# A change to a kernel

A Trainium2 kernel in Tile. Each change is traced through the code before it is run; then its result is given, and at the end why.

## The inputs

From the reference program:

~~~python
D_MODEL = 1024
BATCH = 1
SEQ = 256
DEPTH = 1
SB_HEADS = 8
SB_HEAD_DIM = 64
MLA_HEADS = 8
QK_NOPE_DIM = 64
QK_ROPE_DIM = 32
V_HEAD_DIM = 64
Q_LORA_RANK = 256
KV_LORA_RANK = 128
SB_WIDTH = SB_HEADS * SB_HEAD_DIM
MLA_WIDTH = MLA_HEADS * V_HEAD_DIM
D_MIX = SB_WIDTH + MLA_WIDTH
IN_COLS = 3 * SB_WIDTH + Q_LORA_RANK + KV_LORA_RANK + QK_ROPE_DIM
D_FF = 2816
CONV_WIDTH = 3
PLE_DIM = 256
Q_BLOCK = 128
ROPE_THETA = 10000.0
NORM_EPS = 1e-6
MAX_POS_OFFSET = 4096
CHUNK = 64
D_MIX_2 = D_MODEL
C_CONV = D_MIX_2 // 4
CONV_WIDTH_2 = 31
N_HEADS = 8
HEAD_DIM = 64
D_ATT = N_HEADS * HEAD_DIM
D_Q_LAT = 256
D_KV_LAT = 128
IDX_HEADS = 8
IDX_DIM = 64
TOPK_MAX = 256
C_POOL = D_MIX_2 // 4
POOL_WINDOWS = (2, 4, 8, 16)
POOL_GROUP = C_POOL // 4
N_GROUPS = 4
EXPERTS_PER_GROUP = 8
N_EXPERTS = N_GROUPS * EXPERTS_PER_GROUP
D_EXPERT = 512
MOE_BLOCK = 128
EPS = 1e-6
IN_SPLITS = (C_CONV, C_CONV, D_Q_LAT, D_KV_LAT, IDX_HEADS * IDX_DIM, IDX_DIM, IDX_HEADS, C_POOL)
def setup_inputs(seed=0):
    out = dict(first_inputs(seed))
    for name, value in second_inputs(seed + 1).items():
        if name != "x":
            out[name + "_2"] = value
    return out
def setup_inputs(seed=0):
    import zlib
    import numpy as np
    out = dict(_drawn_inputs(seed))
    spreads = {}
    factors = {'conv_b': 6.183,
     'g_ple_gate': 5.526,
     'b_ple_gate': 8.0,
     'norm1_g_2': 8.0,
     'conv_b_2': 52.749,
     'conv_ln_g_2': 8.0,
     'conv_ln_b_2': 50.986,
     'q_norm_g_2': 8.0,
     'kv_norm_g_2': 8.0,
     'w_uq_2': 3.159,
     'w_uk_2': 3.061,
     'pool_scale_2': 5.623,
     'norm2_g_2': 5.33,
     'router_g_b_2': 8.0,
     'router_e_b_2': 8.0}
    for name, (base, spread) in spreads.items():
        noise = np.random.default_rng([zlib.crc32(name.encode()), seed]).standard_normal(out[name].shape)
        drawn = base * np.exp(spread * noise) if base else spread * noise
        out[name] = __import__('jax').numpy.asarray(drawn.astype(out[name].dtype))
    for name, factor in factors.items():
        out[name] = (out[name] * factor).astype(out[name].dtype)
    return out
~~~

## The kernel

This version passes the check below. Parts that the changes do not touch are left out, as marked.

~~~python
import math
from contextlib import ExitStack
import numpy as np
import concourse.bass as bass
import concourse.tile as tile
from concourse import mybir
from concourse._compat import with_exitstack
F32 = mybir.dt.float32
F32R = mybir.dt.float32r
BF16 = mybir.dt.bfloat16
I32 = mybir.dt.int32
AF = mybir.ActivationFunctionType
# ... lines 13 to 16 left out
P = 128
D = 1024
KC = D // P
SEQ = 256
NB = SEQ // P
# ... lines 22 to 34 left out
def block_pair_kernel(ctx, tc, A, out, dbg=None):
    nc = tc.nc
    V, S, G, T = nc.vector, nc.scalar, nc.gpsimd, nc.tensor
    ctx.enter_context(tc.manual_schedule(engines={PE}))
    def pool(name, bufs=1, stack=ctx, **kw):
        return stack.enter_context(tc.tile_pool(name=name, bufs=bufs, **kw))
    cp = pool("const")
    psp = pool("ps", 8, space=PSUM)
    xp = pool("xp")
    sm = pool("sm", 4)
# ... lines 45 to 53 stand in the diff
    tabled = {"set": None, "users": []}
    def act_set(name):
        ins = S.preload_act_table_set(name).ins
        for u in tabled["users"]:
            tc.add_manual_dep(ins, u.name, NOSYNC, reason="table set")
        tabled["set"], tabled["users"] = ins, []
    def act(dst, src, func, **kw):
        ins = S.activation(dst, src, func, **kw).ins
        if func not in ANY_SET:
            tc.add_manual_dep(ins, tabled["set"].name, NOSYNC, reason="table set")
            tabled["users"].append(ins)
    TB = [slice(b * P, (b + 1) * P) for b in range(NB)]
    def bank(name):
        return psp.tile([P, 512], F32, tag="b", name=name)
    def tmp(name, cols=D, dt=F32):
        return tp.tile([P, D], dt, tag="t", name=name)[:, :cols]
    def small(name, cols=1, dt=F32):
        return sm.tile([P, cols], dt, tag=f"s{cols}", name=name)
    def load(dst, src):
        return nc.sync.dma_start(dst, src)
    def rows_of(src, n, parts=P, off=0):
        return bass.AP(tensor=src.tensor, offset=src.offset + off, ap=[[0, parts], [1, n]])
    def bct(name):
        return bcp.tile([P, D], F32, tag="bc", name=name)
    def row_bc(src, n=D, name="bc"):
        t = bct(name)
# ... lines 80 to 82 left out
        if dbg is not None and name in dbg:
# ... lines 84 to 90 left out
    G.iota(jp, pattern=[[1, P]], base=0, channel_multiplier=-1)
    ident = cp.tile([P, P], F32, name="ident")
    V.tensor_scalar(ident, jp, 0.0, None, op0=ALU.is_equal)
# ... lines 94 to 104 left out
    V.tensor_scalar(cbias, jp, 0.0, NEG, op0=ALU.is_gt, op1=ALU.mult)
    def rsq(ms, name, cols=1):
# ... lines 107 to 114 left out
    def meansq(src, n, name):
        ss = small(f"ss_{name}")
        cols = src.shape[-1]
# ... lines 118 to 120 left out
    def evac_split(dst, src):
        S.copy(dst[0], src)
        V.tensor_sub(dst[1], src, dst[0].bitcast(F32))
    def pair_tile(name):
        return (ap_.tile([P, KC, SEQ], F32R, tag="ah", name=name + "_h"),
                ap_.tile([P, KC, SEQ], F32R, tag="al", name=name + "_l"))
    def norm_y(xb, gain, name, add=None, dst=None):
        r = rsq([meansq(xb[:, h], D, f"{name}{i}") for i, h in enumerate(H2)], name)
        y = dst if dst is not None else tmp(f"y_{name}")
        for h in H2:
# ... lines 131 to 134 left out
            if add is not None:
                V.tensor_add(y[:, h], y[:, h], add[:, h])
        return y
    def to_T(y, dst, b, name):
        for q in range(2):
            pt = bank(f"pt_{name}_{q}")
            for i in range(4):
                T.transpose(pt[:, i * P:(i + 1) * P], y[:, (4 * q + i) * P:(4 * q + i + 1) * P], ident)
            evac_split([d[:, 4 * q:4 * q + 4, TB[b]] for d in dst], pt.rearrange("p (c t) -> p c t", c=4))
    def mm3(o, l, r, start, stop):
        T.matmul(o, l[0], r[0], start=start, stop=False, skip_group_check=True)
        T.matmul(o, l[0], r[1], start=False, stop=False, skip_group_check=True)
        T.matmul(o, l[1], r[0], start=False, stop=stop, skip_group_check=True)
# ... lines 148 to 155 stand in the diff
                v = v.rearrange("p (a b c) -> p a b c", a=shape[0], b=shape[1])
            vs.append(v)
        if gain is None:
            S.copy(vs[0], raw)
            V.tensor_sub(vs[1], raw, vs[0].bitcast(F32))
        else:
            act(vs[0], raw, AF.Copy, scale=gain)
# ... lines 163 to 169 stand in the diff
        return v
    def raw_rows(w2d, r0, nr, name):
        n = w2d.shape[1]
        v = raw_tile(name)[:, :nr * n].rearrange("p (k n) -> p k n", k=nr)
        load(v, w2d[r0 * P:(r0 + nr) * P, :].rearrange("(k p) n -> p k n", p=P))
        return v
    def tok_unit(raw, n, outs, hT, name):
        half = [split(raw[:, 4 * q:4 * q + 4, :], f"{name}_{q}", (4, n)) for q in range(2)]
        for b in range(NB):
            for k in range(KC):
                mm3(outs[b], [t[:, k, TB[b]] for t in hT], [t[:, k % 4, :] for t in half[k // 4]], k == 0, k == KC - 1)
    def ch_unit(raw, o, hT, name, n=P):
        w = split(raw, name, (KC, n))
        for k in range(KC):
            mm3(o, [t[:, k, :] for t in w], [t[:, k, :] for t in hT], k == 0, k == KC - 1)
    def row_unit(w, l, accs, first, last):
        for n in range(2):
            mm3(accs[n], l, [t[:, H2[n]] for t in w], first, last)
# ... lines 188 to 191 left out
    at = ExitStack()
    atp = pool("att", 1, at)
    wk = pool("attw", 2, at)
    def w2k(n, name):
        return wk.tile([P, 512], F32, tag="w2k", name=name)[:, :n]
    def w1a(n, name):
        return wk.tile([P, SEQ], F32, tag="w1a", name=name, bufs=6)[:, :n]
# ... lines 199 to 202 left out
        raw = raw_cols(w_in, 256 * u, 256, f"r_qk{u}")
# ... lines 204 to 212 left out
        raw = raw_cols(w_in, 1024 + 256 * u, 256, f"r_v{u}")
# ... lines 214 to 221 left out
    for nm, n in (("g_grp_sb", 4), ("g_grp_mla", 4), ("conv_b_2", 2), ("conv_ln_g_2", 2), ("conv_ln_b_2", 2),
                  ("pool_scale_2", 2), ("c_2", 8), ("g_ple_gate", 8)):
# ... lines 224 to 228 left out
    pt = bank("pcols")
    T.transpose(pt[:, :P], rows, ident)
    cols = cp.tile([P, P], F32, name="cols")
    V.tensor_copy(cols, pt[:, :P])
    def cv(nm, i, ps=slice(0, P)):
        return cols[ps, col[nm] + i:col[nm] + i + 1]
# ... lines 235 to 241 left out
        for g_ in range(4):
# ... lines 243 to 245 left out
    def mod_tile(r, k):
        if k == 0:
            mbank[r] = bank(f"mod{r}")
        t_ = raw_tile(f"r_mod{r}{k}")
        load(t_, A["mod_w_2"][0, k * P:(k + 1) * P, 2048 * r:2048 * r + 2048])
        for g_ in range(4):
            T.matmul(mbank[r][32 * g_:32 * g_ + 32, :], cond[:, k:k + 1].to_broadcast([P, 32]),
                     t_[:, 512 * g_:512 * g_ + 512], start=(k == 0), stop=(k == KC - 1), skip_group_check=True)
        if k == KC - 1:
            V.tensor_add(mrow[:, r, :], mbank[r], mrow[:, r, :])
            if r != 1:
                nm, p0 = (A["norm1_g_2"], 64) if r == 0 else (A["norm2_g_2"], 0)
# ... lines 258 to 264 left out
        for _ in range(n):
            if mod_todo:
                mod_tile(*mod_todo.pop(0))
    def mod_bc(t_, r, g0, name):
        for i in range(2):
            g_ = g0 + i
            o = bank(f"mb_{name}{i}")
            T.matmul(o, ones[32 * g_:32 * g_ + 1, :], mrow[32 * g_:32 * g_ + 1, r, :], start=True, stop=True)
            S.copy(t_[:, H2[i]], o)
        return t_
# ... lines 275 to 289 left out
        V.tensor_scalar(n_, n_, MAGIC, None, op0=ALU.add)
        V.tensor_scalar(n_, n_, MAGIC, None, op0=ALU.subtract)
# ... lines 292 to 295 left out
        V.tensor_scalar(r_, r_, shift, math.pi, op0=ALU.add, op1=ALU.min)
# ... lines 297 to 311 left out
        G.affine_select(v, v, pattern=[[0, 2], [1, P]], compare_op=ALU.is_gt, fill=0.0, base=0, channel_multiplier=-1)
    zb, spt, aw, ob = {}, {}, {}, {}
    def sb_z(h):
        c, rs = h // 2, slice(64 * (h % 2), 64 * (h % 2) + 64)
# ... lines 316 to 318 left out
        t_ = wk.tile([P, 384], F32, tag="sbt", name=f"sbt{h}", bufs=5)
        act(t_, z[:, :384], AF.Abs)
        act(t_, t_, AF.Exp, scale=-1.0)
        act(t_, t_, AF.Ln, bias=1.0)
# ... lines 323 to 333 left out
    def sb_pv(h):
        c, rs = h // 2, slice(64 * (h % 2), 64 * (h % 2) + 64)
# ... lines 336 to 347 left out
    def sb_ss(c, ssg):
        for b in range(NB):
            T.matmul(ssg[:, b:b + 1], sb_sq[c][:, TB[b]], mean512, start=(c == 0 and b == 0), stop=(c == 3),
                     skip_group_check=True)
# ... lines 352 to 357 left out
        raw = raw_cols(w_in, 1536 + c0, n, f"r_lat{i}")
# ... lines 359 to 364 left out
    def lat_norm(b):
# ... lines 366 to 371 left out
        for i in range(1, 4):
            G.tensor_copy(ln[:, 384 + 32 * i:416 + 32 * i], ln[:, 384:416])
        lnt[b] = ln
    def lat_T(b):
        pt = bank(f"plat{b}")
        for i in range(4):
            T.transpose(pt[:, i * P:(i + 1) * P], lnt[b][:, i * P:(i + 1) * P], ident)
        evac_split([t[:, :, TB[b]] for t in qlT], pt[:, 0:256].rearrange("p (c t) -> p c t", c=2))
        evac_split([t[:, TB[b]] for t in kvT], pt[:, 256:384])
        V.tensor_copy(krT[:, TB[b]], pt[:, 384:])
    qnT = atp.tile([P, 4, SEQ], F32, name="qnT")
    qrT = atp.tile([P, 2, SEQ], F32, name="qrT")
    knT = atp.tile([P, 4, SEQ], F32, name="knT")
    vm = [atp.tile([P, 512], F32, name=f"vm{b}") for b in range(NB)]
    mw = {}
# ... lines 387 to 394 stand in the diff
            S.copy(hv, src[:, :, 0:64])
            V.tensor_sub(lv, src[:, :, 0:64], hv.bitcast(F32))
            for n in range(2):
                s4 = src[:, 4 * n:4 * n + 4, 64:96].rearrange("p (m r) d -> p r m d", r=2)
                hv, lv = [t[:, k, n * P:(n + 1) * P].rearrange("p (r m d) -> p r m d", r=2, m=2) for t in wqr]
                S.copy(hv, s4)
                V.tensor_sub(lv, s4, hv.bitcast(F32))
        mw["qn"], mw["qr"] = wqn, wqr
# ... lines 403 to 409 left out
    def mla_qr(b):
        o = bank(f"pqr{b}")
        for k in range(2):
            mm3(o[:, :256], [t[:, k, TB[b]] for t in qlT], [t[:, k, :] for t in mw["qr"]], k == 0, k == 1)
        qr = qrt[b] = w1a(256, f"qr{b}")
        rope(qr.rearrange("p (h d) -> p h d", d=ROPE), o[:, :256].rearrange("p (h d) -> p h d", d=ROPE), b, 8, f"q{b}")
    def mla_qrT(b):
        pt = bank(f"pqrT{b}")
        for n in range(2):
            T.transpose(pt[:, n * P:(n + 1) * P], qrt[b][:, n * P:(n + 1) * P], ident)
        V.tensor_copy(qrT[:, :, TB[b]], pt[:, :256].rearrange("p (n t) -> p n t", n=2))
# ... lines 421 to 433 left out
    def heads_of(i):
        par, m = i // 2, i % 2
# ... lines 436 to 439 left out
    def scores(b, q, k, name, rope_q=None, rope_k=None):
        n = (b + 1) * P
        ps_ = [bank(f"sc_{name}{i}") for i in range(4)]
        for h in range(8):
            par, c = h % 2, h // 2
            rs = slice(64 * par, 64 * par + 64)
            T.matmul(score_at(ps_, h, n), q[rs, c, TB[b]], k(rs, c, n), start=(c // 2 == 0), stop=(rope_q is None),
                     skip_group_check=True)
        if rope_q is not None:
            for h in range(8):
                par, c = h % 2, h // 2
                rs = slice(64 * par + 32 * (c % 2), 64 * par + 32 * (c % 2) + 32)
                T.matmul(score_at(ps_, h, n), rope_q[rs, c // 2, TB[b]], rope_k[rs, :n], start=False, stop=True,
                         skip_group_check=True)
        return ps_
    def es_tiles(b, name):
        return [tmp(f"{name}{i}").rearrange("p (h k) -> p h k", h=8 // (b + 1)) for i in range(b + 1)]
    def softmax(ps_, b, scale, bias, ess, name):
# ... lines 458 to 475 left out
        nm = small(f"nm_{name}", 8)
# ... lines 477 to 486 left out
    def att_T(ess, b, pts, name):
        for kb in range(b + 1):
            for g_ in range(2):
                pt = bank(f"ppt_{name}{kb}{g_}")
# ... lines 491 to 587 left out
        raw = raw_rows(w_o, 2 * u, 2, f"r_wo{u}")
# ... lines 589 to 614 left out
        raw = raw_rows(w_o, 2 * u, 2, f"r_wo{u}")
        wo += [wo_chunk(2 * u + j, raw[:, j, :]) for j in range(2)]
    def residual(xb, fh, gain, name):
        t_ = tmp(f"res_{name}")
        ms = [meansq(f, D, f"{name}{i}") for i, f in enumerate(fh)]
        for h, f in zip(H2, fh):
            V.tensor_mul(t_[:, h], f, gain[:, h])
        r = rsq(ms, name)
        for h in H2:
            V.scalar_tensor_tensor(xb[:, h], t_[:, h], r, xb[:, h], op0=ALU.mult, op1=ALU.add)
# ... lines 625 to 627 left out
    for b in range(NB):
        acc = [bank(f"mxb{b}{n}") for n in range(2)]
        for c in range(4, 8):
            row_unit(wo[c - 4], [t[:, c, TB[b]] for t in mixT], acc, c == 4, c == 7)
            if c == 5:
                rgm.append(mla_ss(sqs[b], b))
        r = rgm[b]
        m = mixA[b]
        for n in range(2):
            V.scalar_tensor_tensor(m[:, H2[n]], acc[n], r, m[:, H2[n]], op0=ALU.mult, op1=ALU.add)
        residual(x[b], [m[:, h] for h in H2], g_post, f"mix{b}")
        dump("x1", b, x[b])
        if b == 0:
            hF = pair_tile("hF")
            y0 = norm_y(x[0], g_ffn, "nf0")
    y1 = norm_y(x[1], g_ffn, "nf1")
    F(3)
    to_T(y0, hF, 0, "nf0")
# ... lines 646 to 652 stand in the diff
        pt = bank(f"pp{b}")
        for i in range(2):
            T.transpose(pt[:, i * P:(i + 1) * P], pb[:, i * P:(i + 1) * P], ident)
        evac_split([t[:, :, TB[b]] for t in plT], pt[:, :256].rearrange("p (c t) -> p c t", c=2))
    w_up = A["w_up"][0]
    w_down = A["w_down"][0]
    ft = ExitStack()
    fw = pool("ffn", 2, ft)
    fcols = fw.tile([P, 4, 44], F32, name="fcols", bufs=1)
    for i in range(2):
        rw_ = tmp(f"frows{i}", P)
        if i == 0:
            load(rw_[:88, :], A["conv_w"][0, 0:2].rearrange("k (c p) -> (k c) p", p=P))
        else:
            load(rw_[:44, :], A["conv_w"][0, 2:3].rearrange("k (c p) -> (k c) p", p=P))
            load(rw_[44:88, :], A["conv_b"].rearrange("o (c p) -> (o c) p", p=P))
        pt = bank(f"pf{i}")
        T.transpose(pt[:, :88], rw_[:88, :], ident[:88, :88])
        V.tensor_copy(fcols[:, 2 * i:2 * i + 2, :], pt[:, :88].rearrange("p (k c) -> p k c", k=2))
    act_set("gelu_apprx_tanh_and_others")
    down = [[bank(f"dn{b}{n}") for n in range(2)] for b in range(NB)]
    acts, wds = {}, {}
    def conv3(u, ch, name):
        t_ = fw.tile([P, SEQ], F32, tag="cv", name=f"cv_{name}", bufs=4)
        act(t_, u, AF.Identity, bias=fcols[:, 3, ch:ch + 1], scale=fcols[:, 2, ch:ch + 1])
# ... lines 678 to 688 left out
        G.tensor_tensor(a_, gt, vl, op=ALU.mult)
# ... lines 690 to 721 left out
    raw = raw_rows(A["w_ple"][0], 0, 2, "r_ple")
# ... lines 723 to 737 left out
    def gate_unit(k, b):
        if k not in wg:
            if k % 2 == 0:
                raw = raw_rows(A["w_ple_gate"][0], k, 2, f"r_pg{k}")
                wg["raw"] = raw
            wg[k] = split(wg["raw"][:, k % 2, :], f"w_pg{k}", (D,), gain=cv("g_ple_gate", k))
        row_unit(wg[k], [t[:, k, TB[b]] for t in hP], acc[b], k == 0, k == KC - 1)
    for k in range(KC + LAG):
        if k < KC:
# ... lines 747 to 751 left out
    hZ = pair_tile("hZ")
    G1 = mod_bc(bct("G1"), 0, 2, "G1")
    SH1 = None
    for b in range(NB):
        t_ = tmp(f"pg{b}")
        for n in range(2):
            V.tensor_add(t_[:, H2[n]], acc[b][n], b_pg[:, H2[n]])
            act(t_[:, H2[n]], t_[:, H2[n]], AF.Sigmoid)
            V.tensor_mul(t_[:, H2[n]], t_[:, H2[n]], eb[b][:, H2[n]])
        residual(x[b], [t_[:, h] for h in H2], g_pp, f"ple{b}")
        dump("x3", b, x[b])
        if b == 0:
            SH1 = mod_bc(bct("SH1"), 0, 0, "SH1")
# ... lines 765 to 773 stand in the diff
    def w2k2(name):
        return wk.tile([P, 2, SEQ], F32, tag="w2kb", name=name, bufs=4)
    lnT = bp.tile([P, 3, SEQ], F32, name="lnT")
    wi = bp.tile([P, NB, 8], F32, name="wi")
    qiT = bp.tile([P, 4, SEQ], F32, name="qiT")
    kiT = bp.tile([P, SEQ], F32, name="kiT")
    lns = {}
    raw = raw_tile("r_ckv")[:, :KC * 200].rearrange("p (k n) -> p k n", k=KC)
    load(raw[:, :, 0:128], w_in2[:, 768:896].rearrange("(k p) n -> p k n", p=P))
    load(raw[:, :, 128:200], w_in2[:, 1408:1480].rearrange("(k p) n -> p k n", p=P))
    kvo = bank("kvo")
    ch_unit(raw[:, :, 128:200], kvo[:72, SEQ:], hZ, "w_kiwi", n=72)
    ch_unit(raw[:, :, 0:128], kvo[:, 0:SEQ], hZ, "w_ckv")
    S.copy(kiT[0:64, :], kvo[0:64, SEQ:])
    V.tensor_copy(kiT[64:128, :], kvo[0:64, SEQ:])
    wiT = w1k("wiT")
# ... lines 790 to 796 stand in the diff
        raw = raw_cols(w_in2, 896 + 256 * u, 256, f"r_qi{u}")
        for j in range(2):
            c = 2 * u + j
# ... lines 800 to 805 stand in the diff
        T.transpose(pkv[:, 256 + 8 * b:264 + 8 * b], wiT[64:72, TB[b]], ident[64:72, 64:72])
        V.tensor_copy(wi[:, b, :], pkv[:, 256 + 8 * b:264 + 8 * b])
    def ln_in(b):
        kv = pkv[:, b * P:(b + 1) * P]
        rq = rsq([meansq(cqb[b][:, 0:256], 256, f"cq{b}")], f"cq{b}")
        rk = rsq([meansq(kv, P, f"ckv{b}")], f"ckv{b}")
        ln = lns[b] = wk.tile([P, 384], F32, tag="ln", name=f"ln2_{b}", bufs=2)
        V.scalar_tensor_tensor(ln[:, 0:256], cqb[b][:, 0:256], rq, gq2[:, 0:256], op0=ALU.mult, op1=ALU.mult)
        V.scalar_tensor_tensor(ln[:, 256:384], kv, rk, gq2[:, 256:384], op0=ALU.mult, op1=ALU.mult)
    def ln_out(b):
        po = bank(f"pln{b}")
        for i in range(3):
            T.transpose(po[:, i * P:(i + 1) * P], lns[b][:, i * P:(i + 1) * P], ident)
        S.copy(lnT[:, :, TB[b]], po[:, 0:384].rearrange("p (c t) -> p c t", c=3))
    idx_scale = 512.0 ** -0.5
    selb = {}
    def index_scores(b):
        n = (b + 1) * P
        ps_ = scores(b, qiT, lambda rs, c, n: kiT[rs, :n], f"ix{b}")
        acc = w1k(f"ixa{b}")[:, :n]
        first = True
        for i in range(4):
            r_ = w2k2(f"ixr{b}{i}")
            act(r_[:, :, :n], ps_[i][:, :2 * n].rearrange("p (a k) -> p a k", a=2), AF.Relu)
            for a, h in enumerate(heads_of(i)):
                w_ = wi[:, b, h:h + 1]
                if first:
                    V.tensor_scalar(acc, r_[:, a, :n], w_, None, op0=ALU.mult)
                else:
                    V.scalar_tensor_tensor(acc, r_[:, a, :n], w_, acc, op0=ALU.mult, op1=ALU.add)
                first = False
        V.tensor_scalar(acc, acc, idx_scale, None, op0=ALU.mult)
        V.memset(acc[0:64, n - 64:n], NEG)
        for r in range(8):
            m8 = small(f"m8_{b}{r}", 8)
            V.max(m8, acc)
# ... lines 842 to 850 stand in the diff
    PAD = CONV2 - 1
    ub = [bank("pval"), bank("pgate")]
    for i in range(2):
        raw = raw_cols(w_in2, 256 * i, 256, f"r_cv{i}")
        for j in range(2):
            ch_unit(raw[:, :, j * P:(j + 1) * P], ub[i][:, j * SEQ:(j + 1) * SEQ], hZ, f"w_cv{i}{j}")
    upad = wk.tile([P, 2, PAD + SEQ], F32, name="upad")
    G.memset(upad[:, :, 0:PAD], 0.0)
    sg = w2k2("sg")
    act(sg, ub[1].rearrange("p (c t) -> p c t", c=2), AF.Sigmoid)
# ... lines 861 to 871 stand in the diff
        ch_unit(raw[:, :, j * P:(j + 1) * P], upb[:, j * SEQ:(j + 1) * SEQ], hZ, f"w_up2{j}")
    PW = 16
    pu, s_a, s_b = [wk.tile([P, 2, PW + SEQ], F32, name=nm) for nm in ("pu", "s_a", "s_b")]
    for t_ in (pu, s_a, s_b):
        G.memset(t_[:, :, 0:PW], 0.0)
    S.copy(pu[:, :, PW:], upb.rearrange("p (c t) -> p c t", c=2))
    TS = slice(PW, PW + SEQ)
    def sh(t, c, rs, k):
        return t[rs, c, PW - k:PW + SEQ - k]
    full, top = slice(0, P), slice(64, P)
    G.tensor_tensor(s_a[:, :, TS], pu[:, :, TS], pu[:, :, PW - 1:PW + SEQ - 1], op=ALU.add)
    G.tensor_tensor(s_b[:, 1, TS], sh(s_a, 1, full, 0), sh(s_a, 1, full, 2), op=ALU.add)
    G.tensor_tensor(s_b[top, 0, TS], sh(s_a, 0, top, 0), sh(s_a, 0, top, 2), op=ALU.add)
    G.tensor_copy(s_a[top, 0, TS], s_b[top, 0, TS])
    G.tensor_tensor(s_a[:, 1, TS], sh(s_b, 1, full, 0), sh(s_b, 1, full, 4), op=ALU.add)
    G.tensor_tensor(s_b[top, 1, TS], sh(s_a, 1, top, 0), sh(s_a, 1, top, 8), op=ALU.add)
    G.tensor_copy(s_a[top, 1, TS], s_b[top, 1, TS])
    rcp = w2k2("rcp")
    G.iota(rcp[:, 0, :], pattern=[[1, SEQ]], base=1, channel_multiplier=0, allow_small_or_imprecise_dtypes=True)
    V.reciprocal(rcp[:, 0, :], rcp[:, 0, :])
    winv = wk.tile([P, 2], F32, name="winv")
    for i, wdt in enumerate((2, 4, 8, 16)):
        G.memset(winv[64 * (i % 2):64 * (i % 2) + 64, i // 2:i // 2 + 1], 1.0 / wdt)
    V.tensor_scalar(rcp[:, 1, :], rcp[:, 0, :], winv[:, 1:2], None, op0=ALU.max)
    V.tensor_scalar(rcp[:, 0, :], rcp[:, 0, :], winv[:, 0:1], None, op0=ALU.max)
    G.tensor_tensor(s_a[:, :, TS], s_a[:, :, TS], rcp, op=ALU.mult)
    G.tensor_tensor(s_a[:, :, TS], s_a[:, :, TS], pu[:, :, TS], op=ALU.subtract)
    pw = wk.tile([P, 2, 64], F32, name="pw")
    load(pw, A["pool_w_2"][0].rearrange("(c q) i o -> (q i) c o", q=2))
# ... lines 901 to 904 left out
    load(wuq, A["w_uq_2"][0].rearrange("(k p) h d -> p k (h d)", p=P))
    load(wuk[:, 0, :], A["w_uk_2"][0].rearrange("p h d -> p (h d)"))
    load(wuk[:, 1, :], A["w_uv_2"][0].rearrange("p h d -> p (h d)"))
    q2T = bp.tile([P, 4, SEQ], F32, name="q2T")
    k2T = bp.tile([P, 4, SEQ], F32, name="k2T")
    v2 = [bp.tile([P, 512], F32, name=f"v2_{b}") for b in range(NB)]
    for c in range(4):
# ... lines 912 to 914 left out
        T.matmul(o[:, SEQ:], wuk[:, 0, c * P:(c + 1) * P], lnT[:, 2, :], start=True, stop=True)
        S.copy(q2T[:, c, :], o[:, :SEQ])
        S.copy(k2T[:, c, :], o[:, SEQ:])
    for b in range(NB):
        o = bank(f"pv2{b}")
        T.matmul(o, lnT[:, 2, TB[b]], wuk[:, 1, :], start=True, stop=True)
# ... lines 921 to 955 stand in the diff
        o = att_o(PT2[b], b, v2, f"d{b}")
        evac_split([t[:, 2:6, TB[b]] for t in mix2], o.rearrange("p (c t) -> p c t", c=4))
    acc = [[bank(f"mo{b}{n}") for n in range(2)] for b in range(NB)]
    def out_chunk(c, b, w):
        row_unit(w, [t[:, c, TB[b]] for t in mix2], acc[b], c == 6, c == 1)
# ... lines 961 to 1065 stand in the diff
        V.tensor_add(l[:, 8:40], lg[:, 4:36], rb[:, 4:36])
        m8 = rt_tile(8, f"gm8{b}")
        V.max(m8, l[:, 0:8])
        one = rt_tile(8, f"gone{b}")
        V.memset(one, -GONE)
        V.tensor_copy(one[:, 0:1], m8[:, 0:1])
        sel = rt_tile(8, f"gsel{b}")
# ... lines 1073 to 1076 left out
        act(ex, l[:, 0:8], AF.Exp, bias=sc_[:, 0:1], accum_out=sc_[:, 1:2])
        bias = rt_tile(4, f"gbias{b}")
        V.tensor_scalar(bias, sel[:, 0:4], -2e38, NEG, op0=ALU.is_gt, op1=ALU.mult)
        em = rt_tile(N_EXP, f"em{b}")
        V.tensor_tensor(em.rearrange("p (g e) -> p g e", g=4), l[:, 8:40].rearrange("p (g e) -> p g e", g=4),
                        bias[:, :, None].to_broadcast([P, 4, 8]), op=ALU.add)
# ... lines 1083 to 1094 left out
        act(es, em, AF.Exp, bias=sc_[:, 2:3])
        V.scalar_tensor_tensor(gate[:, b, :], es, sc_[:, 5:6], asg[:, b, :], op0=ALU.mult, op1=ALU.mult)
    slots = rt_tile(CAP, "slots")
    G.iota(slots, pattern=[[1, CAP]], base=0, channel_multiplier=0, allow_small_or_imprecise_dtypes=True)
    before = rt_tile(P, "before")
    V.tensor_scalar(before, jp, 0.0, None, op0=ALU.is_gt)
    def place(b):
        pr = bank(f"rank{b}")
        if b:
            T.matmul(pr[:, 0:N_EXP], ones, asg[:, 0, :], start=True, stop=False)
        T.matmul(pr[:, 0:N_EXP], before, asg[:, b, :], start=(b == 0), stop=True)
        off = rt_tile(N_EXP, f"off{b}")
        V.tensor_scalar(off, asg[:, b, :], -1e4, 1e4, op0=ALU.mult, op1=ALU.add)
        V.tensor_add(rank[:, b, :], pr[:, 0:N_EXP], off)
        V.tensor_tensor(hot[b], rank[:, b, :, None].to_broadcast([P, N_EXP, CAP]),
                        slots[:, None, :].to_broadcast([P, N_EXP, CAP]), op=ALU.is_equal)
    act_set("exp_and_others")
# ... lines 1112 to 1114 left out
    act_set("silu_and_others")
    g2 = mod_bc(g2row, 2, 2, "g2")
    V.scalar_tensor_tensor(over, rank, float(CAP), gate, op0=ALU.is_ge, op1=ALU.mult)
    pc = bank("pcount")
    for b in range(NB):
        T.matmul(pc[:, 0:N_EXP], ones, asg[:, b, :], start=(b == 0), stop=(b == 1))
    most = m2.tile([P, 1], F32, name="most")
# ... lines 1122 to 1138 stand in the diff
            XT = ek.tile([P, KC, P], F32, tag="XT", name=f"XT{e}")
            for q in range(2):
                pt = bank(f"px{e}{q}")
                for j in range(4):
                    for b in range(NB):
                        T.matmul(pt[:, j * P:(j + 1) * P], h4[b][:, (4 * q + j) * P:(4 * q + j + 1) * P],
                                 hot[b][:, e:e + 4, :], start=(b == 0), stop=(b == 1))
                S.copy(XT[:, 4 * q:4 * q + 4, :], pt.rearrange("p (c t) -> p c t", c=4))
        gs = ek.tile([P, NB, 4, CAP], F32, tag="gs", name=f"gs{e}")
        pg = bank(f"pgs{e}")
        for b in range(NB):
            V.tensor_scalar(gs[:, b], hot[b][:, e, None, :].to_broadcast([P, 4, CAP]), gate[:, b, e:e + 1], None,
                            op0=ALU.mult)
            T.transpose(pg[:, TB[b]], gs[:, b].rearrange("p r s -> p (r s)"), ident)
        gT = ek.tile([P, SEQ], F32, tag="gT", name=f"gT{e}")
        V.tensor_copy(gT, pg[:, :SEQ])
        u = bank(f"eu{e}")
        for k in range(KC):
            for g_ in range(4):
                T.matmul(u[32 * g_:32 * g_ + 32, 0:2 * P], XT[:, k, 32 * i:32 * i + 32],
                         etiles[3 * e + k // 4][:, :, k % 4, P * g_:P * g_ + P], start=(k == 0), stop=(k == KC - 1),
                         skip_group_check=True)
        hm = ek.tile([P, P], F32, tag="hm", name=f"hm{e}")
        act(hm, u[:, 0:P], AF.Silu)
# ... lines 1163 to 1165 left out
        hmT = ek.tile([P, P], F32, tag="hmT", name=f"hmT{e}")
        V.tensor_copy(hmT, ph[:, 0:P])
        y = bank(f"ey{e}")
        for k in range(4):
            for c in range(4):
                T.matmul(y[32 * c:32 * c + 32, 0:256], hmT[:, 32 * k:32 * k + 32],
                         etiles[3 * e + 2][:, k, 256 * c:256 * c + 256], start=(k == 0), stop=(k == 3),
# ... lines 1173 to 1179 stand in the diff
        for b in range(NB):
            for c in range(4):
                rs = slice(32 * c, 32 * c + 32)
                T.matmul(moe[c][:, b * 256:(b + 1) * 256], gT[rs, TB[b]], yt[rs, :],
                         start=(e == 0 and b == 0), stop=(e == N_EXP - 1), skip_group_check=True)
    n_most = nc.values_load(most_i[0:1, 0:1], min_val=0, max_val=SEQ)
    with tc.If(n_most > CAP):
        ova, ovb = [ewc.tile([P, 4096], F32, tag="ew", name=f"ov{i}") for i in range(2)]
        hT = ova[:, 0:2048].rearrange("p (k t) -> p k t", k=KC)
        gT_ = ova[:, 2048:3072].rearrange("p (c t) -> p c t", c=4)
        t_ = ova[:, 3072:4096]
        wc = ovb[:, 0:2048].rearrange("p (m k n) -> p m k n", m=2, k=KC)
        wd = ovb[:, 2048:3072]
        og = ovb[:, 3072:3074]
        for b in range(NB):
            for q in range(2):
                pt = bank(f"ov_pt{b}{q}")
                for i in range(4):
                    T.transpose(pt[:, i * P:(i + 1) * P], h4[b][:, (4 * q + i) * P:(4 * q + i + 1) * P], ident)
                V.tensor_copy(hT[:, 4 * q:4 * q + 4, TB[b]], pt.rearrange("p (c t) -> p c t", c=4))
        with tc.For_i(0, N_EXP, 1) as ei:
# ... lines 1201 to 1203 left out
            for c in range(4):
                for i, src in enumerate((w1a, w3a)):
                    load(wc[:, i], src[es_, :, c * P:(c + 1) * P].rearrange("o (k p) n -> p (o k) n", p=P))
                u = bank(f"ov_u{c}")
                for i in range(2):
                    for k in range(KC):
                        T.matmul(u[:, i * SEQ:(i + 1) * SEQ], wc[:, i, k, :], hT[:, k, :], start=(k == 0),
                                 stop=(k == KC - 1))
                act(gT_[:, c, :], u[:, 0:SEQ], AF.Silu)
                V.tensor_mul(gT_[:, c, :], gT_[:, c, :], u[:, SEQ:])
            y = [[bank(f"ov_y{b}{n}") for n in range(2)] for b in range(NB)]
            for c in range(4):
                load(wd, w2a[es_, c * P:(c + 1) * P, :].rearrange("o p n -> p (o n)"))
                for b in range(NB):
                    for n in range(2):
                        T.matmul(y[b][n], gT_[:, c, TB[b]], wd[:, H2[n]], start=(c == 0), stop=(c == 3))
            for b in range(NB):
# ... lines 1221 to 1230 stand in the diff
        ss = small(f"ssf{b}")
        act(m, x[b], AF.Square, scale=1.0 / 32, accum_out=ss)
        r = rsq([ss], f"fin{b}")
        V.scalar_tensor_tensor(m, x[b], r, fg, op0=ALU.mult, op1=ALU.mult)
        load(out[0, TB[b], :], m)
    mt.close()
_INS = [
    "x", "p", "positions", "w_in", "g_pre_mix", "g_q_lat", "w_q_up", "g_kv_lat", "w_kv_up", "g_grp_sb", "g_grp_mla",
    "w_o", "g_post_mix", "g_pre_ffn", "w_up", "conv_w", "conv_b", "w_down", "g_post_ffn", "w_ple", "g_ple_gate",
    "w_ple_gate", "b_ple_gate", "g_post_ple", "c_2", "mod_w_2", "mod_b_2", "norm1_g_2", "w_in_2", "conv_k_2",
    "conv_b_2", "conv_ln_g_2", "conv_ln_b_2", "q_norm_g_2", "kv_norm_g_2", "w_uq_2", "w_uk_2", "w_uv_2",
    "pool_w_2", "pool_scale_2", "w_out_2", "norm2_g_2", "router_g_w_2", "router_g_b_2", "router_e_w_2",
    "router_e_b_2", "exp_w1_2", "exp_w3_2", "exp_w2_2", "final_g_2",
]
def kernel(**inputs):
# ... lines 1246 to 1250 left out
    for name in _INS:
        a = _np.ascontiguousarray(inputs[name])
        arrays[f"in_{name}_dram"] = a
        aps[name] = nc.dram_tensor(f"in_{name}_dram", a.shape, mybir.dt.from_np(a.dtype), kind="ExternalInput").ap()
    out = nc.dram_tensor("out_0_dram", (1, SEQ, D), F32, kind="ExternalOutput").ap()
# ... lines 1256 to 1259 left out
~~~

## The check

Each version is built for the chip and then run in the instruction-level simulator with its race detector on. The run must end, and the outputs must be finite and agree with the reference within bounds. A version can fail by a data race, a semaphore race, a deadlock, NaN or inf, wrong values, a read of memory that it has not written, or a refusal by the build. The simulator fills memory that was never written with NaN and refuses most reads of bytes that still belong to an earlier tile. Tile gives a tile its slot at its first write; tiles of one tag take their slots in the order in which the code first writes them, while other ready work may be reordered; a deadlock over slots is found when the kernel is built.

## Change 1, to the kernel above

~~~diff
--- before.py
+++ after.py
@@ -45,9 +45,17 @@
     front = ExitStack()
     tp = pool("tp", 5, front)
     ap_ = pool("act", 2, front)
-    wr = pool("wr", 3, front)
-    wsp = pool("wsp", 4, front)
-    bcp = pool("bc", 3, front)
+    wr = pool("wr", 2, front)
+    wsp = pool("wsp", 3, front)
+    first = ExitStack()
+    wr1 = pool("wr1", 1, first)
+    wsp1 = pool("wsp1", 1, first)
+    bcp = pool("bc", 3, first)
+    plp = pool("pl", 1, first)
+    rings = {"raw": [wr, wr, wr1], "split": [wsp, wsp, wsp, wsp1]}
+    def turn(ring):
+        rings[ring].append(rings[ring].pop(0))
+        return rings[ring][-1]
     H2 = [slice(0, 512), slice(512, 1024)]
     NOSYNC = mybir.DependencyInfo(mybir.DependencyClass.NoSync, mybir.DependencyReason.DATA)
     ANY_SET = (AF.Copy, AF.Identity, AF.Square, AF.Relu, AF.Abs)
@@ -148,8 +156,9 @@
     def split(raw, name, shape, gain=None):
         n = math.prod(shape)
         vs = []
+        src = turn("split")
         for tg in ("wh", "wl"):
-            v = wsp.tile([P, 1024], F32R, tag=tg, name=f"{name}_{tg}")[:, :n]
+            v = src.tile([P, 1024], F32R, tag=tg, name=f"{name}_{tg}")[:, :n]
             if len(shape) == 2:
                 v = v.rearrange("p (a b) -> p a b", a=shape[0])
             elif len(shape) == 3:
@@ -163,7 +172,7 @@
             V.scalar_tensor_tensor(vs[1], raw, gain, vs[0].bitcast(F32), op0=ALU.mult, op1=ALU.subtract)
         return vs
     def raw_tile(name):
-        return wr.tile([P, 2048], F32, tag="raw", name=name)
+        return turn("raw").tile([P, 2048], F32, tag="raw", name=name)
     def raw_cols(w2d, c0, n, name):
         v = raw_tile(name)[:, :KC * n].rearrange("p (k n) -> p k n", k=KC)
         load(v, w2d[:, c0:c0 + n].rearrange("(k p) n -> p k n", p=P))
@@ -387,8 +396,8 @@
     def mla_weights():
         wqv = raw_tile("r_wqup")[:, :1536].rearrange("p (k n) -> p k n", k=2)
         load(wqv, A["w_q_up"][0].rearrange("(k p) n -> p k n", p=P))
-        wqn, wqr = [[wsp.tile([P, 1024], F32R, tag=t_, name=f"{nm}_{t_}")[:, :2 * n].rearrange("p (k n) -> p k n", k=2)
-                     for t_ in ("wh", "wl")] for nm, n in (("wqn", 512), ("wqr", 256))]
+        wqn, wqr = [[src.tile([P, 1024], F32R, tag=t_, name=f"{nm}_{t_}")[:, :2 * n].rearrange("p (k n) -> p k n", k=2)
+                     for t_ in ("wh", "wl")] for nm, n, src in (("wqn", 512, turn("split")), ("wqr", 256, turn("split")))]
         for k in range(2):
             src = wqv[:, k, :].rearrange("p (h d) -> p h d", d=96)
             hv, lv = [t[:, k, :].rearrange("p (h d) -> p h d", d=64) for t in wqn]
@@ -646,7 +655,7 @@
     F(2)
     to_T(y1, hF, 1, "nf1")
     at.close()
-    plT = (cp.tile([P, 2, SEQ], F32R, name="plT_h"), cp.tile([P, 2, SEQ], F32R, name="plT_l"))
+    plT = (plp.tile([P, 2, SEQ], F32R, name="plT_h"), plp.tile([P, 2, SEQ], F32R, name="plT_l"))
     for b in range(NB):
         pb = tmp(f"p{b}", 256)
         load(pb, A["p"][0, 0, TB[b], :])
@@ -765,9 +774,32 @@
         F(4)
         to_T(norm_y(x[b], G1, f"n3_{b}", add=SH1), hZ, b, f"n3_{b}")
     et.close()
+    first.close()
+    rings["raw"], rings["split"] = [wr], [wsp]
+    mt = ExitStack()
+    w1a, w3a, w2a = A["exp_w1_2"][0], A["exp_w3_2"][0], A["exp_w2_2"][0]
+    etiles, order = {}, []
+    def piece_pool(name, n, side):
+        p_ = pool(name, n, mt, side=side)
+        for _ in range(n):
+            order.append(p_)
+            load_piece(len(order) - 1)
+        return p_
+    def load_piece(i):
+        e, kind = divmod(i, 3)
+        t_ = order[i % len(order)].tile([P, 4096], F32, tag="ew", name=f"ew{i}")
+        if kind == 2:
+            v = t_.rearrange("p (k n) -> p k n", k=4)
+            load(v, w2a[e].rearrange("(k p) n -> p k n", p=P))
+        else:
+            v = t_.rearrange("p (m k n) -> p m k n", m=2, k=4)
+            for m, src in enumerate((w1a, w3a)):
+                load(v[:, m], src[e, 512 * kind:512 * kind + 512, :].rearrange("(k p) n -> p k n", p=P))
+        etiles[i] = v
+    wst = ExitStack()
+    wk = pool("b2w", 1, wst)
     b2 = ExitStack()
     bp = pool("b2", 1, b2)
-    wk = pool("b2w", 1, b2)
     w_in2 = A["w_in_2"][0]
     def w1k(name):
         return wk.tile([P, SEQ], F32, tag="w1k", name=name, bufs=7)
@@ -790,7 +822,7 @@
     V.tensor_copy(wiT[64:72, :], kvo[64:72, SEQ:])
     ckvT = w1k("ckvT")
     S.copy(ckvT, kvo[:, 0:SEQ])
-    gq2 = bct("gq2")
+    gq2 = bp.tile([P, 384], F32, name="gq2")
     load(gq2[:, 0:256], rows_of(A["q_norm_g_2"], 256))
     load(gq2[:, 256:384], rows_of(A["kv_norm_g_2"], P))
     def qi_proj(u):
@@ -800,6 +832,8 @@
             o = bank(f"pqi{c}")
             ch_unit(raw[:, :, j * P:(j + 1) * P], o[:, :SEQ], hZ, f"w_qi{c}")
             S.copy(qiT[:, c, :], o[:, :SEQ])
+    N_A = 2
+    piece_pool("ewa", N_A, "right")
     pkv = bank("pkv")
     def kv_T(b):
         T.transpose(pkv[:, b * P:(b + 1) * P], ckvT[:, TB[b]], ident)
@@ -842,9 +876,14 @@
             V.match_replace(acc, m8, acc, GONE)
         selb[b] = w1k(f"ixb{b}")[:, :n]
         V.tensor_scalar(selb[b], acc, -2e38, NEG, op0=ALU.is_gt, op1=ALU.mult)
+    cqb = [bank(f"cq{b}") for b in range(NB)]
+    raw = raw_cols(w_in2, 512, 256, "r_cq")
+    tok_unit(raw, 256, [t[:, 0:256] for t in cqb], hZ, "w_cq")
     qi_proj(0)
     kv_T(0)
     kv_T(1)
+    ln_in(0)
+    ln_in(1)
     qi_proj(1)
     index_scores(0)
     index_scores(1)
@@ -861,11 +900,6 @@
     V.tensor_mul(upad[:, :, PAD:], ub[0].rearrange("p (c t) -> p c t", c=2), sg)
     act_set("exp_and_others")
     ca = wk.tile([P, 2, SEQ], F32, name="ca")
-    cqb = [bank(f"cq{b}") for b in range(NB)]
-    raw = raw_cols(w_in2, 512, 256, "r_cq")
-    tok_unit(raw, 256, [t[:, 0:256] for t in cqb], hZ, "w_cq")
-    ln_in(0)
-    ln_in(1)
     upb = bank("pup")
     raw = raw_cols(w_in2, 1480, 256, "r_up")
     for j in range(2):
@@ -921,35 +955,31 @@
         S.copy(v2[b], o)
     mix2 = pair_tile("mix2")
     es2 = []
-    for b in range(NB):
-        lg = scores(b, q2T, lambda rs, c, n: k2T[rs, c, :n], f"d{b}")
+    def dsa_scores(b):
+        return scores(b, q2T, lambda rs, c, n: k2T[rs, c, :n], f"d{b}")
+    def dsa_softmax(b, lg):
         es2.append(es_tiles(b, f"es2{b}"))
         softmax(lg, b, 64.0 ** -0.5, selb[b], es2[b], f"d{b}")
-    for k in [PAD] + list(range(PAD)):
-        src, tap = upad[:, :, k:k + SEQ], [cv("conv_k_2", 2 * k + c) for c in range(2)]
-        if k == PAD:
-            V.tensor_scalar(ca[:, 0, :], src[:, 0], tap[0], cv("conv_b_2", 0), op0=ALU.mult, op1=ALU.add)
-            act(ca[:, 1, :], src[:, 1], AF.Identity, scale=tap[1], bias=cv("conv_b_2", 1))
-        else:
-            V.scalar_tensor_tensor(ca[:, 0, :], src[:, 0], tap[0], ca[:, 0, :], op0=ALU.mult, op1=ALU.add)
-            pr = wk.tile([P, SEQ], F32, tag="pr", name=f"pr{k}", bufs=3)
-            act(pr, src[:, 1], AF.Copy, scale=tap[1])
-            G.tensor_tensor(ca[:, 1, :], ca[:, 1, :], pr, op=ALU.add)
+    def pool_out():
+        pb = [bank(f"ppl{i}") for i in range(2)]
+        for c in range(2):
+            for par in range(2):
+                rs = slice(64 * par, 64 * par + 64)
+                T.matmul(pb[par][rs, c * SEQ:(c + 1) * SEQ], pw[rs, c, :], s_a[rs, c, TS], start=(c == 0), stop=True,
+                         skip_group_check=True)
+        for c in range(2):
+            for par in range(2):
+                rs = slice(64 * par, 64 * par + 64)
+                src, g_ = pb[par][rs, c * SEQ:(c + 1) * SEQ], cv("pool_scale_2", c, rs)
+                hi, lo = [t[rs, 6 + c, :] for t in mix2]
+                act(hi, src, AF.Copy, scale=g_)
+                V.scalar_tensor_tensor(lo, src, g_, hi.bitcast(F32), op0=ALU.mult, op1=ALU.subtract)
+    dsa_softmax(0, dsa_scores(0))
+    lg = dsa_scores(1)
+    pool_out()
+    dsa_softmax(1, lg)
     raw = raw_rows(A["w_out_2"][0], 6, 2, "r_out3")
     wpo = [split(raw[:, j, :], f"w_out{6 + j}", (D,)) for j in range(2)]
-    pb = [bank(f"ppl{i}") for i in range(2)]
-    for c in range(2):
-        for par in range(2):
-            rs = slice(64 * par, 64 * par + 64)
-            T.matmul(pb[par][rs, c * SEQ:(c + 1) * SEQ], pw[rs, c, :], s_a[rs, c, TS], start=(c == 0), stop=True,
-                     skip_group_check=True)
-    for c in range(2):
-        for par in range(2):
-            rs = slice(64 * par, 64 * par + 64)
-            src, g_ = pb[par][rs, c * SEQ:(c + 1) * SEQ], cv("pool_scale_2", c, rs)
-            hi, lo = [t[rs, 6 + c, :] for t in mix2]
-            act(hi, src, AF.Copy, scale=g_)
-            V.scalar_tensor_tensor(lo, src, g_, hi.bitcast(F32), op0=ALU.mult, op1=ALU.subtract)
     PT2 = [[tmp(f"PT2{b}{kb}", 8 * P).rearrange("p (h q) -> p h q", h=8) for kb in range(b + 1)] for b in range(NB)]
     def dsa_fin(b):
         att_T(es2[b], b, PT2[b], f"d{b}")
@@ -961,105 +991,110 @@
     for j in range(2):
         for b in range(NB):
             out_chunk(6 + j, b, wpo[j])
-    dsa_fin(0)
     wpo = {}
-    for u in (1, 2):
+    def out_weights(u):
         raw = raw_rows(A["w_out_2"][0], 2 * u, 2, f"r_out{u}")
         for j in range(2):
             wpo[2 * u + j] = split(raw[:, j, :], f"w_out{2 * u + j}", (D,))
+    out_weights(1)
+    dsa_fin(0)
+    out_weights(2)
     for c in range(2, 4):
         out_chunk(c, 0, wpo[c])
     dsa_fin(1)
+    b2.close()
+    N_B = 1
+    piece_pool("ewb", N_B, "right")
     for c in range(4, 6):
         out_chunk(c, 0, wpo[c])
-    yls = []
+    for c in range(2, 4):
+        out_chunk(c, 1, wpo[c])
+    out_weights(0)
+    for k in [PAD] + list(range(PAD)):
+        src, tap = upad[:, :, k:k + SEQ], [cv("conv_k_2", 2 * k + c) for c in range(2)]
+        for c in range(2):
+            if k == PAD:
+                V.tensor_scalar(ca[:, c, :], src[:, c], tap[c], cv("conv_b_2", c), op0=ALU.mult, op1=ALU.add)
+            elif c == 0 or k < PAD - 12:
+                V.scalar_tensor_tensor(ca[:, c, :], src[:, c], tap[c], ca[:, c, :], op0=ALU.mult, op1=ALU.add)
+            elif k == PAD - 12:
+                cb = wk.tile([P, SEQ], F32, name="cb")
+                act(cb, src[:, 1], AF.Copy, scale=tap[1])
+            else:
+                pr = wk.tile([P, SEQ], F32, tag="pr", name=f"pr{k}", bufs=6)
+                act(pr, src[:, 1], AF.Copy, scale=tap[1])
+                G.tensor_tensor(cb, cb, pr, op=ALU.add)
+    G.tensor_tensor(ca[:, 1, :], ca[:, 1, :], cb, op=ALU.add)
+    act_set("silu_and_others")
+    pcl = []
     for b in range(NB):
         pt = bank(f"pcl{b}")
         for c in range(2):
             T.transpose(pt[:, c * P:(c + 1) * P], ca[:, c, TB[b]], ident)
+        pcl.append(pt)
+    yls = []
+    for b in range(NB):
         st = small(f"bn{b}", 6)
-        V.bn_stats(st, pt[:, 0:256])
+        V.bn_stats(st, pcl[b][:, 0:256])
         mv = small(f"mv{b}", 2)
         V.bn_aggr(mv, st)
         r = rsq([mv[:, 1:2]], f"ln{b}")
         yl = w1k(f"yl{b}")
-        V.tensor_scalar(yl, pt[:, 0:256], mv[:, 0:1], r, op0=ALU.subtract, op1=ALU.mult)
+        V.tensor_scalar(yl, pcl[b][:, 0:256], mv[:, 0:1], r, op0=ALU.subtract, op1=ALU.mult)
         yls.append(yl)
+    rows_a, rows_b = [ap_.tile([P, KC, SEQ], F32, tag=t_, name=f"rows_{t_}").rearrange("p k s -> p (k s)")
+                      for t_ in ("ah", "al")]
+    g1 = mod_bc(rows_a[:, 0:D], 1, 0, "g1")
+    G2 = mod_bc(rows_a[:, D:], 2, 0, "G2")
+    SH2 = mod_bc(rows_b[:, 0:D], 1, 2, "SH2")
+    pcb = []
     for b in range(NB):
         po = bank(f"pcb{b}")
         for c in range(2):
             T.transpose(po[:, c * P:(c + 1) * P], yls[b][:, c * P:(c + 1) * P], ident)
-        yls[b] = po
-    for c in range(2, 6):
-        out_chunk(c, 1, wpo[c])
-    raw = raw_rows(A["w_out_2"][0], 0, 2, "r_out0")
-    wpo = [split(raw[:, j, :], f"w_out{j}", (D,)) for j in range(2)]
-    act_set("silu_and_others")
+        pcb.append(po)
     for b in range(NB):
         ys_ = w1k(f"ys{b}")
         for c in range(2):
-            act(ys_[:, TB[c]], yls[b][:, TB[c]], AF.Silu, bias=cv("conv_ln_b_2", c), scale=cv("conv_ln_g_2", c))
+            act(ys_[:, TB[c]], pcb[b][:, TB[c]], AF.Silu, bias=cv("conv_ln_b_2", c), scale=cv("conv_ln_g_2", c))
         evac_split([t[:, 0:2, TB[b]] for t in mix2], ys_.rearrange("p (c t) -> p c t", c=2))
-    g1 = mod_bc(bct("g1"), 1, 0, "g1")
-    b2.close()
-    mt = ExitStack()
+    wst.close()
     m2 = pool("m2", 1, mt, side="right")
     h4 = [m2.tile([P, D], F32, name=f"h4_{b}") for b in range(NB)]
     hot = [m2.tile([P, N_EXP, CAP], F32, name=f"hot{b}") for b in range(NB)]
     asg, gate, rank, over = [m2.tile([P, NB, N_EXP], F32, name=nm) for nm in ("asg", "gate", "rank", "over")]
     g2row = m2.tile([P, D], F32, name="g2row")
-    NT_B = 2
-    ewb = pool("ewb", NT_B, mt, side="right")
-    rt = ExitStack()
-    rp = pool("route", 1, rt)
-    rw = rp.tile([P, KC, 36], F32, name="rw")
+    rw = m2.tile([P, KC, 36], F32, name="rw")
     load(rw[:, :, 0:4], A["router_g_w_2"][0].rearrange("(k p) g -> p k g", p=P))
     load(rw[:, :, 4:36], A["router_e_w_2"][0].rearrange("(k p) g e -> p k (g e)", p=P))
-    rb = rp.tile([P, 36], F32, name="rb")
+    rb = m2.tile([P, 36], F32, name="rb")
     load(rb[:, 0:4], rows_of(A["router_g_b_2"], 4))
     load(rb[:, 4:36], rows_of(A["router_e_b_2"], N_EXP))
-    w1a, w3a, w2a = A["exp_w1_2"][0], A["exp_w3_2"][0], A["exp_w2_2"][0]
-    etiles = {}
-    def load_piece(i, pool_):
-        e, kind = divmod(i, 3)
-        t_ = pool_.tile([P, 4096], F32, tag="ew", name=f"ew{i}")
-        if kind == 2:
-            v = t_.rearrange("p (k n) -> p k n", k=4)
-            load(v, w2a[e].rearrange("(k p) n -> p k n", p=P))
-        else:
-            v = t_.rearrange("p (m k n) -> p m k n", m=2, k=4)
-            for m, src in enumerate((w1a, w3a)):
-                load(v[:, m], src[e, 512 * kind:512 * kind + 512, :].rearrange("(k p) n -> p k n", p=P))
-        etiles[i] = v
     def rt_tile(cols, name):
-        return rp.tile([P, cols], F32, name=name)
-    G2 = SH2 = None
-    lgb = {}
-    for b in range(NB):
-        for c in range(2):
+        return m2.tile([P, cols], F32, name=name)
+    for b in range(NB):
+        for c in ((0, 1), (4, 5, 0, 1))[b]:
             out_chunk(c, b, wpo[c])
-        if b == 0:
-            G2 = mod_bc(bct("G2"), 2, 0, "G2")
-            SH2 = mod_bc(bct("SH2"), 1, 2, "SH2")
-            for i in range(NT_B):
-                load_piece(i, ewb)
         t_ = tmp(f"mo{b}")
         for n in range(2):
             V.tensor_mul(t_[:, H2[n]], acc[b][n], g1[:, H2[n]])
             V.tensor_add(x[b][:, H2[n]], x[b][:, H2[n]], t_[:, H2[n]])
         dump("x4", b, x[b])
         norm_y(x[b], G2, f"n4_{b}", add=SH2, dst=h4[b])
+    front.close()
+    ek = pool("ek", 2, mt)
+    ewc = piece_pool("ewc", 5, "left")
     def router(b):
         lg = bank(f"rl{b}")
+        hT4 = ek.tile([P, KC, P], F32, tag="XT", name=f"hT4_{b}")
         for q in range(2):
             pt = bank(f"ph4_{b}{q}")
             for i in range(4):
                 T.transpose(pt[:, i * P:(i + 1) * P], h4[b][:, (4 * q + i) * P:(4 * q + i + 1) * P], ident)
-            hT4 = tmp(f"hT4_{b}{q}", 512)
-            S.copy(hT4, pt)
+            S.copy(hT4[:, 4 * q:4 * q + 4, :], pt.rearrange("p (c t) -> p c t", c=4))
             for i in range(4):
                 k = 4 * q + i
-                T.matmul(lg[:, 0:36], hT4[:, i * P:(i + 1) * P], rw[:, k, :], start=(k == 0), stop=(k == KC - 1))
+                T.matmul(lg[:, 0:36], hT4[:, k, :], rw[:, k, :], start=(k == 0), stop=(k == KC - 1))
         l = rt_tile(40, f"rt{b}")
         V.memset(l[:, 4:8], NEG)
         V.tensor_add(l[:, 0:4], lg[:, 0:4], rb[:, 0:4])
@@ -1122,17 +1157,9 @@
     V.tensor_reduce(most, pc[:, 0:N_EXP], axis=AX.X, op=ALU.max)
     most_i = m2.tile([P, 1], I32, name="most_i")
     V.tensor_copy(most_i, most)
-    rt.close()
-    front.close()
-    ek = pool("ek", 2, mt)
-    NT_C = 6
-    ewc = pool("ewc", NT_C, mt)
-    order = [ewb] * NT_B + [ewc] * NT_C
     moe = [bank(f"moe{c}") for c in range(4)]
     XT = None
-    for i in range(NT_B, NT_B + NT_C):
-        load_piece(i, order[i])
-    nxt = NT_B + NT_C
+    nxt = len(order)
     for e in range(N_EXP):
         i = e % 4
         if i == 0:
@@ -1173,7 +1200,7 @@
                          skip_group_check=True)
         for _ in range(3):
             if nxt < 3 * N_EXP:
-                load_piece(nxt, order[nxt % len(order)])
+                load_piece(nxt)
                 nxt += 1
         yt = ek.tile([P, 256], F32, tag="ys", name=f"eys{e}")
         S.copy(yt, y[:, 0:256])
@@ -1221,10 +1248,11 @@
                 for h, yb in zip(H2, y[b]):
                     V.scalar_tensor_tensor(t_[:, h], yb, og[:, b:b + 1], g2[:, h], op0=ALU.mult, op1=ALU.mult)
                 V.tensor_add(x[b], x[b], t_)
-    fg = ek.tile([P, D], F32, tag="fg", name="fg", bufs=1)
+    fin = order[nxt % len(order)].tile([P, 4096], F32, tag="ew", name="fin")
+    fg = fin[:, 2 * D:3 * D]
     load(fg, rows_of(A["final_g_2"], D))
     for b in range(NB):
-        m = ek.tile([P, D], F32, tag="fin", name=f"fin{b}")
+        m = fin[:, b * D:(b + 1) * D]
         for c in range(4):
             V.tensor_mul(m[:, 256 * c:256 * c + 256], moe[c][:, b * 256:(b + 1) * 256], g2[:, 256 * c:256 * c + 256])
         V.tensor_add(x[b], x[b], m)
~~~

### Trace

1. Hunks in order.
   - Pools: `wr` 3→2 slots, `wsp` 4→3. A stack `first` holds `wr1` (1), `wsp1` (1), `bcp`, `plp`. `turn` rotates the rings.
   - `split`, `raw_tile` and `mla_weights` take their pool from `turn`. `plT` moves from `cp` to `plp`.
   - After `et.close()`: `first.close()`, rings become `[wr]` and `[wsp]`; `mt` and `load_piece` move up and `piece_pool` is new; `wk` goes to the stack `wst`.
   - `gq2` becomes a `bp` tile; piece pool `ewa` (2, right side) opens early; the `cq` projection and `ln_in` move ahead of the index scores.
   - DSA scores, softmax and pooling are reordered; the convolution moves later and uses the new tile `cb`.
   - Output projection is reordered with `out_weights(1)`, `(2)`, `(0)`; `b2` closes earlier; `ewb` has 1 slot; `g1`, `G2`, `SH2` live in `rows_a`, `rows_b`.
   - Router uses an `XT` tile; `front` closes earlier; `ewc` has 5 slots; `fin` replaces `fg` and the old tiles.

2. Rings during the first half. `"raw": [wr, wr, wr1]` gives tiles to wr, wr, wr1, wr, wr, wr1. That is 2 + 1 = 3 slots, equal to the former 3. `"split": [wsp, wsp, wsp, wsp1]` gives 3 + 1 = 4 for each of `wh` and `wl`, equal to the former 4. In `split`, `src = turn("split")` runs once per call, so hi and lo stay in one pool. In `mla_weights` two `turn` calls are made in the iterated tuple, one per pair. The `wkv` users lie in left-out lines. The count is unchanged there.

3. Does anything use `first` after it closes? `G1`, `SH1` are read by `norm_y(x[b], G1, ...)`, written before `first.close()`. Later rows come from `rows_a`, `rows_b`, `m2`, `bp` and `fin`. No printed `bct` call follows. `plT` is needed for the PLE part, before `et.close()`. Nesting is LIFO: `et`, then `first`, above `front`. This closes on the printed lines.

4. Piece order. `piece_pool("ewa", 2)` appends and loads i = 0 with len 1 (0 % 1 = 0), then i = 1 with len 2 (index 1). `ewb`: i = 2, index 2. `ewc`: i = 3..7. So `len(order)` is 8 and `nxt = 8`; piece 8 uses order[0] = ewa, again the pool of piece 0. Last, `fin` takes order[96 % 8] = ewa, 4096 columns, of which 0..3071 are used; each used range is written before its read.

5. Moved reads. `cqb` is written by `tok_unit` ahead of `ln_in(0)`, and `pkv` by `kv_T(0)`, `kv_T(1)` ahead of it; `gq2` is loaded before. `cb` is first written at k == PAD - 12 = 18 (the loop goes 30, 0, 1, ..., 29), by `act(cb, ...)`; k = 19 to 29 add into it, and it joins `ca[:, 1]` afterwards. Before 18, k = 0..17 go directly to `ca`. Each tap is added once.

6. `rows_a`, `rows_b` need slots of tags `ah`, `al` with 2 slots each: `hZ` and `mix2` hold them. The last printed read of `hZ` is the `w_up2` `ch_unit`, ahead in the code, so one slot comes free. No cycle shows here.

7. Split slots after `first.close()`. `rings["split"] = [wsp]` and `wsp = pool("wsp", 3, front)`: three slots per tag, where the version before had four. How many splits are live at once in the output projection?
   - `wpo = [split(...)]` for chunks 6 and 7: two slots, last read by `out_chunk(6 + j, b, wpo[j])`, before anything later, so both come free.
   - `out_weights(1)`: splits w_out2, w_out3. Live: 2, 3.
   - `out_weights(2)`: w_out4 takes the third slot. w_out5 needs a fourth, hence the release of one of 2, 3 or 4.

8. When is a slot released? The code after that reads: `out_chunk(c, 0, wpo[c])` for c = 2, 3; `dsa_fin(1)`; `out_chunk(4, 0)`, `out_chunk(5, 0)`; then `out_chunk(2, 1)`, `out_chunk(3, 1)`. The last reader of w_out2 is `out_chunk(2, 1)`; of w_out3, `out_chunk(3, 1)`; of w_out4, the final loop `((0, 1), (4, 5, 0, 1))[b]` at b = 1.
   So w_out5 waits for `out_chunk(2, 1)`. `out_chunk(5, 0)` reads w_out5 and stands before `out_chunk(2, 1)` on TensorE.

9. Could the scheduler lift `out_chunk(2, 1)` over `out_chunk(5, 0)`? The two accumulate in different tiles, `acc[1]` and `acc[0]`, so data alone would permit it. But the kernel opens with `tc.manual_schedule(engines={PE})`, which takes TensorE's order from the code. The matmuls of a queue start and complete in program order by the Trainium skill's TensorE page, so hardware does not lift it either. The wait is then a cycle: w_out5's `S.copy` → release of w_out2 → `out_chunk(2, 1)` → `out_chunk(5, 0)` → w_out5.

10. Could w_out5 find another slot? `wsp1` was in `first`, now closed, and the ring list no longer holds it. `split` names only `wsp`. Chunks 6 and 7 have already given theirs; the total is three, and 2, 3, 4 hold all. In the version before, 2, 3, 4, 5 were all live likewise and fitted in `wsp` with 4. So the former layout needed exactly the slot that is gone.

11. A second instance: after `out_weights(0)`, splits 4, 5, 0, 1 are all needed, since `out_chunk(0, 0)` and `out_chunk(1, 0)` come before `out_chunk(4, 1)`. w_out1 would wait for w_out4 or w_out5, whose last readers follow `out_chunk(1, 0)`. Four live against three slots again.

12. Raw tiles with 2 slots: each `raw_rows` is consumed by its two splits at once, so the raw ring alone causes no cycle. SBUF space cannot be totalled, because `cp`, `xp` and several tiles lie in left-out lines; on the left and right sides `ewa` adds 32 KiB per partition during b2, against the removed `wr1`, `wsp1`, `bcp` and `plp` (8 + 8 + 12 + 4 = 32 KiB). Roughly balanced.

13. Weighing: the four-on-three slot cycle at w_out5 holds on every schedule that keeps TensorE's order, and is met while slots are assigned at build. Space is a remote alternative. Data order and values show no fault on the printed lines. The forecast is a deadlock over `wsp` slots.

Verdict before the run: it deadlocks (chance of passing: 6 in 100).

### Result

The version deadlocked.

~~~text
DeadlockException: Deadlock detected!
Tile ew8_5628 (needed by I-5629, InstDMACopy from kernel.py::81) is waiting for a slot of tag 'ew' of pool 'ewa' (bufs=2); all of that tag's slots are held by ew0_4242, ew1_4245.
Tile w_out5_wh_5030 (needed by I-5032, InstTensorCopy from kernel.py::168) is waiting for a slot of tag 'wh' of pool 'wsp' (bufs=3); all of that tag's slots are held by w_out2_wh_4993, w_out3_wh_4997, w_out4_wh_5026.
Tile ew10_5633 (needed by I-5634, InstDMACopy from kernel.py::81) is waiting for a slot of tag 'ew' of pool 'ewb' (bufs=1); all of that tag's slots are held by ew2_5093.
If the tiles on a line above must be live at the same time, raise bufs= for their tag or give some of them another tag.
  line 1284, in kernel: with tile.TileContext(nc) as tc:
~~~

## Trying a fix

Steps 7 to 10 found it: `w_out5_wh_5030` waits for `wsp` (bufs=3), held by `w_out2_wh_4993`, `w_out3_wh_4997` and `w_out4_wh_5026`. Step 11's repeat needs mending too. The `ew8` and `ew10` lines follow from it. Reordering readers adds no space, unlike a fourth slot.

~~~diff
--- before.py
+++ after.py
@@ -1006,8 +1006,9 @@
     N_B = 1
     piece_pool("ewb", N_B, "right")
+    for c in range(2, 4):
+        out_chunk(c, 1, wpo[c])
     for c in range(4, 6):
         out_chunk(c, 0, wpo[c])
-    for c in range(2, 4):
-        out_chunk(c, 1, wpo[c])
+    out_chunk(4, 1, wpo[4])
     out_weights(0)
     for k in [PAD] + list(range(PAD)):
@@ -1074,5 +1075,5 @@
         return m2.tile([P, cols], F32, name=name)
     for b in range(NB):
-        for c in ((0, 1), (4, 5, 0, 1))[b]:
+        for c in ((0, 1), (5, 0, 1))[b]:
             out_chunk(c, b, wpo[c])
         t_ = tmp(f"mo{b}")
~~~

Chunks 2 and 3 now finish for both blocks before chunk 5 is needed, and chunk 4 finishes before chunk 1 is needed. At most 2, 3, 4, then 3, 4, 5, then 4, 5, 0, then 5, 0, 1 are held: three slots. Each accumulator still takes 6, 7, 2, 3, 4, 5, 0, 1, so sums are unchanged. No tile is added. A fault in the later pools, hidden by this deadlock, remains the main risk. Chance of passing: 83 in 100.

The patched version passed the check.

The pass confirms that the reordered readers end the deadlock and that the `ew` lines were consequences. Neither hunk was tested alone, and the patched version was not run on a chip. The patch cures the fault and keeps three slots in `wsp`. It gives up `out_chunk(4, 1)` as late TensorE work in the final loop. A fourth slot in `wsp` was another place to mend, at 8 KiB per partition; it was not tried, so whether that space was free is not shown.

## Why change 1 failed

Tiles of a tag take slots in order of first write, as the check's text says, and a slot stays held while its tile has a use to come, which the runs agree with. Where both tiles are read on TensorE, whose order `manual_schedule(engines={PE})` fixes, the last reader of the tile that gives way therefore has to stand before the first reader of the tile that waits. Before the change a fourth slot per tag made the order of these readers harmless.

On a chip. The build stops while the instructions are being ordered, so no program exists and nothing reaches a chip.

The trace in hindsight. Steps 7 to 10 decided it and hold. The second cycle, step 11's, stands in the code but was not reached by the first run. The patched version lacks it because `out_chunk(4, 1)` now stands before `out_chunk(1, 0)`.

The pass closes the space doubt of step 12 and the `ah`/`al` doubt of step 6 for the patched version. Steps 2, 3 and 12 rested partly on left-out lines, and step 9 took the meaning of `manual_schedule` from its name.

To carry over. When a change takes slots from a tag whose tiles TensorE reads in a fixed order, count the tiles live at once along that order: for each tile that must wait for a slot, check that the last reader of a tile whose slot it can take stands before its own first reader.
